# A change to a kernel

A Trainium2 kernel in Tile. Each change is traced through the code before it is run; then its result is given, and at the end why.

## The inputs

From the reference program:

~~~python
D_MODEL = 1024
BATCH = 1
SEQ = 256
DEPTH = 2
POOL_WINDOWS = (2, 4, 8, 16)
POOL_GROUPS = len(POOL_WINDOWS)
POOL_GROUP_DIM = D_MODEL // POOL_GROUPS
POOL_WIDTH = POOL_GROUPS * POOL_GROUP_DIM
ATTN_GROUPS = ((128, 1), (512, 4), (2048, 16))
HEADS_PER_GROUP = 4
N_HEADS = HEADS_PER_GROUP * len(ATTN_GROUPS)
HEAD_DIM = D_MODEL // 8
ATTN_WIDTH = N_HEADS * HEAD_DIM
ATTN_OUT = HEADS_PER_GROUP * HEAD_DIM
Q_BLOCK = 64
NEG_INF = -1e30
N_BUCKETS = 32
MAX_DISTANCE = 1024
D_FF = ((8 * D_MODEL // 3 + 255) // 256) * 256
CONV_WIDTH = 3
EPS = 1e-6
SPLITS = [int(s) for s in np.cumsum([POOL_WIDTH, ATTN_WIDTH, ATTN_WIDTH, ATTN_WIDTH, D_MODEL])]
IN_WIDTH = POOL_WIDTH + 3 * ATTN_WIDTH + 2 * D_MODEL
kernel_name = "hybrid_pool_dilated_attn_convffn_encoder"
_drawn_inputs = setup_inputs
def setup_inputs(seed: int = 0) -> dict:
    key = jax.random.key(seed)
    ks = jax.random.split(key, 16)
    f32 = jnp.float32
    def nrm(k, shape, scale):
        return jax.random.normal(k, shape, f32) * scale
    return {
        "x": nrm(ks[0], (BATCH, SEQ, D_MODEL), 1.0),
        "w_in": nrm(ks[1], (DEPTH, D_MODEL, IN_WIDTH), D_MODEL ** -0.5),
        "w_pool": nrm(ks[2], (DEPTH, POOL_GROUPS, POOL_GROUP_DIM, POOL_GROUP_DIM), POOL_GROUP_DIM ** -0.5),
        "pool_scale": 1.0 + nrm(ks[3], (DEPTH, POOL_WIDTH), 0.02),
        "w_a": nrm(ks[4], (DEPTH, POOL_WIDTH, D_MODEL), POOL_WIDTH ** -0.5),
        "w_b": nrm(ks[5], (DEPTH, ATTN_OUT, D_MODEL), ATTN_OUT ** -0.5),
        "w_o": nrm(ks[6], (DEPTH, D_MODEL, D_MODEL), D_MODEL ** -0.5),
        "norm1": 1.0 + nrm(ks[7], (DEPTH, D_MODEL), 0.02),
        "norm2": 1.0 + nrm(ks[8], (DEPTH, D_MODEL), 0.02),
        "w_up": nrm(ks[9], (DEPTH, D_MODEL, 2 * D_FF), D_MODEL ** -0.5),
        "conv_w": nrm(ks[10], (DEPTH, CONV_WIDTH, D_FF), CONV_WIDTH ** -0.5),
        "conv_b": nrm(ks[11], (DEPTH, D_FF), 0.01),
        "w_down": nrm(ks[12], (DEPTH, D_FF, D_MODEL), D_FF ** -0.5),
        "rel_bias": nrm(ks[13], (N_BUCKETS, N_HEADS), 0.2),
        "norm_f": 1.0 + nrm(ks[14], (D_MODEL,), 0.02),
    }
def setup_inputs(seed=0):
    import zlib
    import numpy as np
    out = dict(_drawn_inputs(seed))
    spreads = {}
    factors = {'pool_scale': 4.464,
     'norm1': 3.899,
     'norm2': 2.82,
     'conv_b': 8.0,
     'rel_bias': 3.55,
     'norm_f': 2.887}
    for name, (base, spread) in spreads.items():
        noise = np.random.default_rng([zlib.crc32(name.encode()), seed]).standard_normal(out[name].shape)
        drawn = base * np.exp(spread * noise) if base else spread * noise
        out[name] = __import__('jax').numpy.asarray(drawn.astype(out[name].dtype))
    for name, factor in factors.items():
        out[name] = (out[name] * factor).astype(out[name].dtype)
    return out
~~~

## The kernel

This version passes the check below. Parts that the changes do not touch are left out, as marked.

~~~python
from contextlib import ExitStack
import numpy as np
import concourse.bass as bass
import concourse.tile as tile
from concourse import mybir
from concourse._compat import with_exitstack
from concourse.masks import make_identity
F32 = mybir.dt.float32
F32R = mybir.dt.float32r
AF = mybir.ActivationFunctionType
ALU = mybir.AluOpType
AX = mybir.AxisListType
P = 128
D = 1024
S = 256
DEPTH = 2
KD = D // P
HD = 128
HPG = 4
NG = 3
NH = HPG * NG
AW = NH * HD
DFF = 2816
NF = DFF // P
EPS = 1e-6
NEG = -(2.0**100)
WINDOWS = (2, 4, 8, 16)
PAD = 8
C_Q, C_K, C_V, C_GP, C_GA = 1024, 1024 + AW, 1024 + 2 * AW, 1024 + 3 * AW, 2048 + 3 * AW
NT = 5
WARM = (5, 1)
PAIRS = (0, 1)
POOLED = {15: 0, 17: 1, 19: 2, 21: 3}
ORDER = "a0 g0 v0 a1 g1 a2 g2 a3 g3 a4 g4 r5 d0 d1 d2 d3 d4"
RING = 16
TWOS = (16, 20, 24, 28, 32, 36, 39, 43, 47, 51, 55)
VISITS = {
# ... lines 38 to 40 left out
HALVES = (slice(0, 512), slice(512, D))
SEGMENTS = (HALVES, (slice(0, 512), slice(512, 768), slice(768, D)))
def _buckets(rel):
    n = -rel
    ret = (n < 0).astype(np.int32) * 16
    n = np.abs(n)
    large = 8 + (np.log(np.maximum(n, 1) / 8) / np.log(1024 / 8) * 8).astype(np.int32)
    large = np.minimum(large, 15)
    return (ret + np.where(n < 8, n, large)).astype(np.int32)
# ... lines 50 to 62 left out
def _edge_table():
    rows = []
    for w in WINDOWS:
        h = w // 2
        left = [w / (i + h) for i in range(h)]
        right = [w / (S - i + h) for i in range(S - h + 1, S)]
        rows.append(left + right + [1.0] * (16 - w + 1))
    return np.asarray(rows, np.float32).reshape(1, 64)
class Weights:
    RAW, BUFS, LOOK = 3, 5, 3
    def __init__(self, tc, pool, idle):
        self.tc, self.nc, self.pool, self.idle = tc, tc.nc, pool, idle
        self.loads, self.pieces = [], []
        self.n_loaded, self.n_split, self.n_got = 0, 0, 0
        self.raw, self.split = {}, {}
        self.live = set()
        self.behind, self.n_behind = (), 0
        self.n_scaled, self.gains = 0, None
        self.due = 0
    def add(self, src, shape, cuts, tag=None):
        n = len(self.loads)
        self.loads.append((src, shape, tag))
        return [(n, cut, c_shape) for cut, c_shape in cuts]
    def use(self, pieces, slots=()):
        slots = list(slots) + [None] * len(pieces)
        self.pieces += [p + (slot,) for p, slot in zip(pieces, slots)]
    def load(self, upto):
        while self.n_loaded < min(upto, len(self.loads)):
            src, shape, tag = self.loads[self.n_loaded]
            name = f"raw{self.n_loaded}"
            if tag is None:
                t = self.pool.tile([P, *shape], F32, tag="raw", bufs=self.RAW, name=name)
            else:
                t = self.idle.tile([P, *shape], F32, tag=tag, name=name)
            parts = [(t[:, :, j], one) for j, one in enumerate(src)] if type(src) is tuple else [(t, src)]
            for out, one in parts:
                self.nc.sync.dma_start(out=out, in_=one)
            self.raw[self.n_loaded] = t
            self.n_loaded += 1
    def load_by(self, n):
        src, shape, tag = self.loads[self.n_loaded]
        t = self.pool.tile([P, *shape], F32, tag="raw", bufs=self.RAW, name=f"raw{self.n_loaded}")
        self.raw[self.n_loaded] = t
        self.n_loaded += 1
        step = shape[0] // n
        for c in range(0, shape[0], step):
            self.nc.sync.dma_start(out=t[:, c : c + step], in_=src[:, c : c + step])
            yield
    def queue_behind(self, insts, n):
        self.behind, self.n_behind = insts, self.n_split + n
    def _split(self, upto):
# ... lines 114 to 116 left out
        while self.n_split < len(self.pieces):
            i = self.n_split
            n, cut, shape, slot = self.pieces[i]
            if i >= upto and (slot is None or i >= max(upto, first + 2) or i >= upto + 4 or i < 4):
                break
            if slot is None and len(self.live) == self.BUFS:
                break
            self.load(n + 1)
# ... lines 125 to 132 left out
    def open_next(self):
        nc, i = self.nc, self.n_split
        n, cut, shape, slot = self.pieces[i]
        if slot is None:
            self.live.add(i)
            h, l = (
                self.pool.tile([P, *shape], F32R, tag=tag, bufs=self.BUFS, name=f"{tag}{i}")
                for tag in ("wh", "wl")
            )
        else:
            tag, part, of = (*slot, 0, 1)[:3]
            if part == 0:
                self.shared = self.idle.tile([P, of, 2, *shape], F32R, tag=tag, name=f"{tag}{i}")
# ... lines 146 to 149 left out
        if i >= self.n_scaled:
            return [(
                lambda: nc.scalar.copy(out=h, in_=src),
                lambda: nc.vector.tensor_sub(out=l, in0=src, in1=h.bitcast(F32)),
            )]
        def scaled(j):
            k = (i * shape[0] + j) % KD
            g = self.gains[:, k : k + 1]
            return (
                lambda: nc.scalar.activation(h[:, j], src[:, j], AF.Copy, scale=g),
                lambda: nc.vector.scalar_tensor_tensor(
                    out=l[:, j], in0=src[:, j], scalar=g, in1=h[:, j].bitcast(F32),
                    op0=ALU.mult, op1=ALU.subtract,
                ),
            )
        return [scaled(j) for j in range(shape[0])]
    def get(self, look=LOOK):
        i = self.n_got
        self.n_got += 1
        self._split(i + 1 + look)
        return i, self.split[i]
    def ahead(self, n):
        self._split(self.n_got + n)
    def free(self, i):
        self.live.discard(i)
@with_exitstack
def encoder(ctx, tc, x, w_in, w_pool, pool_scale, w_a, w_b, w_o, norm1, norm2, w_up, conv_w,
            conv_b, w_down, rel_bias, norm_f, onehot, edges, out):
    nc = tc.nc
    const = ctx.enter_context(tc.tile_pool(name="const", bufs=1))
    wpool = ctx.enter_context(tc.tile_pool(name="weights", bufs=1))
    big = ctx.enter_context(tc.tile_pool(name="big", bufs=1))
    sm = ctx.enter_context(tc.tile_pool(name="small", bufs=2))
    acc = ctx.enter_context(tc.tile_pool(name="acc", bufs=4, space=bass.MemoryType.PSUM))
    mmp = ctx.enter_context(tc.tile_pool(name="mmp", bufs=4, space=bass.MemoryType.PSUM))
    dram = ctx.enter_context(tc.tile_pool(name="dram", bufs=1, space=bass.MemoryType.DRAM))
    W = Weights(tc, wpool, big)
    def cols(w, c0):
        src = w[:, c0 : c0 + 256].rearrange("(k p) c -> p k c", p=P)
        return W.add(
            src, (8, 256), [((lambda t, j=j: t[:, :, j * P : (j + 1) * P]), (8, P)) for j in (0, 1)]
        )
    def rows(w, r0, n=2, c0=0, width=1024, tag=None, pieces=2):
        src = w[r0 : r0 + n * P, c0 : c0 + width].rearrange("(k p) c -> p k c", p=P)
        h = n // pieces
        return W.add(
            src, (n, width), [((lambda t, j=j: t[:, j * h : (j + 1) * h, :]), (h, width)) for j in range(pieces)],
            tag,
        )
    for l in range(DEPTH):
        for g in range(2):
            c0 = C_V + g * 512
            slots = (("m2", 0, 2), ("m2", 1, 2), ("ybig",), ("at2",)) if g == 0 else ()
            for j in range(l > 0 and g == 0, 2):
                tag = "k1" if l == 0 and g == 1 and j == 0 else None
                W.use(rows(w_in[l], j * 512, 4, c0, 512, tag), slots[2 * j : 2 * j + 2])
        if l == 0:
            W.n_scaled = len(W.pieces)
        def half_of(w, c0, half, n):
            for j in range(n):
                W.use(rows(w, j * 512, 4, c0 + half.start, 512))
# ... lines 211 to 213 left out
            half_of(w_in[l], c0, HALVES[0], 2)
        for c in PAIRS:
            q = cols(w_in[l], C_Q + c * 256)
            k = cols(w_in[l], C_K + c * 256)
            if c == 0:
                pool = W.add(
                    w_pool[l].rearrange("g (k p) c -> p (g k) c", p=P), (8, 256),
                    [((lambda t, j=j: t[:, 4 * j : 4 * j + 4, :]), (4, 256)) for j in range(2)],
                )
                q.insert(1, pool[0])
                k.insert(1, pool[1])
            W.use(q + k)
        half_of(w_in[l], C_V + 1024, HALVES[0], 2)
        for half in HALVES:
            half_of(w_in[l], C_GP, half, 2)
        for half in HALVES:
            half_of(w_a[l], 0, half, 2)
            half_of(w_in[l], C_GA, half, 2)
            half_of(w_b[l], 0, half, 1)
        for c in range(4):
            W.use(rows(w_o[l], c * 256))
        slots = (("v1",), ("ybig",), ("at2",))
        for kind, n in ORDER.split():
            n = int(n)
            if kind == "v":
                if l + 1 < DEPTH:
                    W.use(rows(w_in[l + 1], 0, 4, C_V, 512), (("m2", 0, 2), ("m2", 1, 2)))
                continue
            for j in range(2):
                if kind == "d":
                    W.use(rows(w_down[l], (4 * n + 2 * j) * P))
                elif kind == "r":
                    src = w_up[l][j * 512 : (j + 1) * 512].rearrange("(k p) c -> p k c", p=P)
                    c0 = (4 * n * P, 4 * n * P + DFF)
                    W.use(
                        W.add(
                            tuple(src[:, :, c : c + 256] for c in c0), (4, 2, 256),
                            [
                                ((lambda t, j=j: t[:, 2 * j : 2 * j + 2].rearrange("p k h c -> p k (h c)")), (2, 512))
                                for j in (0, 1)
                            ],
                        )
                    )
                else:
                    p = rows(w_up[l], j * 512, 4, (kind == "g") * DFF + 4 * n * P, 512)
                    W.use(p, slots[2 * j : 2 * j + 2] if (kind, n) == ("a", 0) else ())
        W.use(rows(w_down[l], (NF - 2) * P))
    h = const.tile([P, 2, D], F32, name="h")
    xv = x[0].rearrange("(m t) d -> m t d", t=2)
    def gain(src):
        g = sm.tile([P, 2 * D], F32, tag="gain", bufs=1, name="gain")[:, 0:D]
        nc.sync.dma_start(out=g, in_=src.partition_broadcast(P))
        return g
    ident = const.tile([P, P], F32, name="ident")
    mhalf = const.tile([P, 1], F32, name="mhalf")
    gcol = const.tile([P, KD], F32, name="gcol")
    def begin():
        rows8 = sm.tile([KD, P], F32, tag="gain", bufs=1, name="grows")
        nc.scalar.dma_start(out=rows8, in_=norm1[0].rearrange("(k p) -> k p", p=P))
        first, second = W.load_by(4), W.load_by(2)
        def part_of_x(t, n):
            nc.sync.dma_start(out=h[:, t, HALVES[n]], in_=xv[:, t, HALVES[n]])
        part_of_x(0, 0)
        next(first)
        part_of_x(1, 0)
        for _ in range(3):
            next(first)
        part_of_x(0, 1)
        part_of_x(1, 1)
        for _ in range(2):
            next(second)
        W.load(4)
        ones = sm.tile([P, P], F32, tag="s", name="ones")
        nc.vector.memset(ones, 1.0)
        make_identity(nc, ident)
        nc.vector.memset(mhalf, -0.5)
        ps = mmp.tile([P, P], F32, tag="mm", name="gain_ps")
        warm(ps, ones, WARM[0])
        nc.tensor.transpose(ps[:, 0:KD], rows8, ident[:KD, :KD])
        nc.vector.tensor_copy(gcol, ps[:, 0:KD])
        ps = mmp.tile([P, P], F32, tag="mm", name="warm_ps")
        warm(ps, ones, WARM[1])
        return lambda n: warm(ps, ones, n)
    def warm(ps, a, n):
        for _ in range(n):
            nc.tensor.matmul(ps, a, a, start=True, stop=True)
    prm = const.tile([P, DEPTH, 96], F32, name="prm")
    hps = const.tile([P, DEPTH, 8], F32, name="hps")
    edge = const.tile([P, 4, 16], F32, name="edge")
    def load_params():
        nc.sync.dma_start(out=edge.rearrange("p a b -> p (a b)"), in_=edges[0].partition_broadcast(P))
        for l in range(DEPTH):
            rowst = sm.tile([96, P], F32, tag="s", name="prow")
            nc.sync.dma_start(out=rowst[0:66, :], in_=conv_w[l].rearrange("w (f p) -> (w f) p", p=P))
            nc.sync.dma_start(out=rowst[66:88, :], in_=conv_b[l].rearrange("(f p) -> f p", p=P))
            nc.sync.dma_start(out=rowst[88:96, :], in_=pool_scale[l].rearrange("(f p) -> f p", p=P))
            pt = mmp.tile([P, 512], F32, tag="mm", name="prm_ps")
            nc.tensor.transpose(pt[:, :96], rowst, ident[:96, :96])
            nc.vector.tensor_copy(prm[:, l, :], pt[:, :96])
            nc.vector.tensor_scalar_mul(hps[:, l, :], prm[:, l, 88:96], 0.5)
    bt = const.tile([P, HPG, NT * P], F32, name="bt")
    def load_bias():
        oh = big.tile([P, NT * 256], F32, tag="ybig", name="onehot_sb")
        nc.gpsimd.memset(oh, 0.0)
        rb = sm.tile([P, P], F32, tag="s", name="rb")
        nc.gpsimd.memset(rb, 0.0)
        for r in (0, 64):
            nc.sync.dma_start(out=oh[r : r + 33, :], in_=onehot)
            for g in range(NG):
                cc = slice(32 * g, 32 * g + HPG)
                nc.sync.dma_start(out=rb[r : r + 32, cc], in_=rel_bias[:, g * HPG : (g + 1) * HPG])
        for g in range(NG):
            nc.gpsimd.memset(rb[32:33, 32 * g : 32 * g + HPG], 1.0)
        rr = big.tile([P, P], F32R, tag="xn", name="rr")
        nc.vector.tensor_copy(rr, rb)
        nc.vector.tensor_sub(
            out=rr[64:96], in0=rb[64:96], in1=rr[64:96].bitcast(F32)
        )
        ohr = big.tile([P, NT * 256], F32R, tag="m2", name="onehot_r")
        nc.scalar.copy(out=ohr, in_=oh)
        return rr, ohr
    def build_bias(rr, ohr):
        fsb = big.tile([96, NT * 256], F32, tag="q1", name="fsb")
        for c0, groups in ((0, (0, 0)), (512, (0, 1)), (1024, (2,))):
            width = 256 * len(groups)
            ps = acc.tile([P, 512], F32, tag="acc", name="f_ps")
            nc.tensor.matmul(ps[:, :width], rr, ohr[:, c0 : c0 + width], start=True, stop=True)
            for j, g in enumerate(groups):
                cc = slice(j * 256, (j + 1) * 256)
                rows = slice(32 * g, 32 * g + HPG)
                nc.vector.tensor_copy(fsb[rows, c0 + j * 256 : c0 + (j + 1) * 256], ps[rows, cc])
            yield
        fd = dram.tile([1, HPG * NT * 256], F32, name="fd")
        fv = fd[0].rearrange("(h e) -> h e", h=HPG)
        for g, cc in enumerate((slice(0, 768), slice(768, 1024), slice(1024, 1280))):
            nc.gpsimd.dma_start(out=fv[:, cc], in_=fsb[32 * g : 32 * g + HPG, cc])
        for blk, kind in enumerate((2, 0, 1, 3, 4)):
            src = bass.AP(fd.tensor, fd.offset + kind * 256, [[1, P], [NT * 256, HPG], [1, P]])
            nc.gpsimd.dma_start(out=bt[:, :, blk * P : (blk + 1) * P], in_=src)
        yield
    def bias_of(t, hh):
        b = bt[:, hh, P - 1 :] if t else bt[:, hh, 2 * P - 1 :]
        (pstep, pn), _ = b.ap
        return bass.AP(b.tensor, b.offset, [[pstep, pn], [(2, 3)[t] * P, 2], [P, 2], [-1, P]])
    class Norm:
        def __init__(self, fin, ahead=None):
            self.fin, self.ahead = fin, ahead
            self.xn = big.tile([P, 2, D], F32, tag="xn", name="xn")
            self.ss = [sm.tile([P, 4], F32, tag="ss", name="ss") for _ in range(2)]
        def add(self, t, n, cc, ps=None):
            ss = self.ss[t]
            if ps is not None:
                nc.vector.tensor_add(out=h[:, t, cc], in0=ps, in1=h[:, t, cc])
            junk = sm.tile([P, 512], F32, tag="s", name="junk")
            nc.scalar.activation(
                junk[:, 0 : cc.stop - cc.start], h[:, t, cc], AF.Square, scale=D**-0.5,
                accum_out=ss[:, n : n + 1],
            )
            if self.ahead is not None:
                nc.vector.tensor_mul(out=self.xn[:, t, cc], in0=h[:, t, cc], in1=self.ahead[:, cc])
            if n == 0:
                nc.gpsimd.tensor_scalar_add(ss[:, 3:4], ss[:, 0:1], EPS)
            else:
                nc.gpsimd.tensor_add(out=ss[:, 3:4], in0=ss[:, 3:4], in1=ss[:, n : n + 1])
            if cc.stop == D:
                r = sm.tile([P, 1], F32, tag="rstd", name="rstd")
                nc.gpsimd.tensor_tensor(out=r, in0=ss[:, 3:4], in1=mhalf, op=ALU.pow)
                return lambda: self.fin(t, r, self.xn[:, t, :])
            return None
    def to_channels(x2, psum, g):
        tag = "acc" if psum is acc else "mm"
        def fin(t, r, xn):
            for n in range(4):
                cc = slice(n * 256, (n + 1) * 256)
                nc.vector.scalar_tensor_tensor(
                    out=xn[:, cc], in0=h[:, t, cc], scalar=r[:, 0:1], in1=g[:, cc],
                    op0=ALU.mult, op1=ALU.mult,
                )
            for n in range(2):
                pt = psum.tile([P, 4, P], F32, tag=tag, name="xt_ps")
                ks = slice(4 * n, 4 * n + 4)
                for k in range(4):
                    c0 = (4 * n + k) * P
                    nc.tensor.transpose(pt[:, k, :], xn[:, c0 : c0 + P], ident)
                oh, ol = (x2[:, ks, part, t, :] for part in (0, 1))
                last = [
                    nc.scalar.copy(out=oh, in_=pt),
                    nc.vector.tensor_sub(out=ol, in0=pt, in1=oh.bitcast(F32)),
                ]
                if n == 0:
                    yield
            if t == 1:
                W.queue_behind(last, 6)
        return fin
    def store(t, r, xn):
        ov = out[0].rearrange("(m t) d -> m t d", t=2)
        nc.vector.tensor_scalar_mul(xn[:, 0:512], xn[:, 0:512], r[:, 0:1])
        nc.sync.dma_start(out=ov[:, t, 0:512], in_=xn[:, 0:512])
        nc.scalar.mul(out=xn[:, 512:], in_=xn[:, 512:], mul=r[:, 0:1])
        nc.sync.dma_start(out=ov[:, t, 512:], in_=xn[:, 512:])
        yield
    later = []
    def flush():
        while later:
            later.pop(0)()
    def chunk_mm(ps, wh, wl, xh, xl, nk):
        for k in range(nk):
            nc.tensor.matmul(ps, wh(k), xh[:, k], start=(k == 0), stop=False)
            nc.tensor.matmul(ps, wh(k), xl[:, k], start=False, stop=False)
            nc.tensor.matmul(ps, wl(k), xh[:, k], start=False, stop=(k == nk - 1))
    def two_sums(ps, wh, wl, x2, nk):
        for k in range(nk):
            nc.tensor.matmul(ps, wh(k), x2[:, k], start=(k == 0), stop=False)
        for k in range(nk):
            nc.tensor.matmul(ps[:, 1], wl(k), x2[:, k, 0], start=False, stop=(k == nk - 1))
    def proj(x2):
        i, (wh, wl) = W.get()
        flush()
        ps = mmp.tile([P, 2, S], F32, tag="mm", name="proj_ps")
        two_sums(ps, lambda k: wh[:, k, :], lambda k: wl[:, k, :], x2, KD)
        W.free(i)
        return ps[:, 0], ps[:, 1]
    def halves(a):
        return a.rearrange("p (t m) -> p t m", t=2)
    def in_order(a):
        return a.rearrange("p (m t) -> p t m", t=2)
    def add_up(out, sums):
        nc.scalar.copy(out=out, in_=sums[1])
        nc.vector.tensor_add(out=out, in0=sums[0], in1=out)
    def row_mm(ps, ah, al, wh, wl, first, last):
        nc.tensor.matmul(ps, ah, wh, start=first, stop=False)
        nc.tensor.matmul(ps, ah, wl, start=False, stop=False)
        nc.tensor.matmul(ps, al, wh, start=False, stop=last)
    def residual_mm(parts, n, done, hold=4, fill=None, ahead=0):
        ps = [[acc.tile([P, 512], F32, tag="acc", name="res_ps") for _ in range(2)] for _ in range(2)]
        def one(part, ps_, t, cc, start, stop):
            ah, al, wh, wl = part
            row_mm(ps_, ah[:, t], al[:, t], wh[:, 0, cc], wl[:, 0, cc], start, stop)
        held = []
        for k in range(n):
            ah, al = parts(k)
            i, (wh, wl) = W.get(W.LOOK + ahead * (k >= n - hold - 2))
            flush()
            part = (ah, al, wh, wl)
            if k < n - hold:
                for t in range(2):
                    for c in range(2):
                        one(part, ps[t][c], t, slice(c * 512, c * 512 + 512), k == 0, False)
                W.free(i)
            else:
                held.append((i, part))
            yield
        then, half = None, None
        for t in range(2):
            for m, cc in enumerate(SEGMENTS[t]):
                c, c0 = divmod(cc.start, 512)
                res = ps[t][c][:, c0 : c0 + cc.stop - cc.start]
                if c0:
                    nc.vector.tensor_add(out=h[:, t, cc], in0=res, in1=h[:, t, cc])
                    res = mmp.tile([P, cc.stop - cc.start], F32, tag="mm", name="res2_ps")
                for j, (i, part) in enumerate(held):
                    one(part, res, t, cc, c0 != 0 and j == 0, j == hold - 1)
                if half:
                    run(half)
                    half = None
                if then and m:
                    half = then()
                    next(half)
                    then = None
                then = done(t, m, cc, res) or then
        if half:
            run(half)
        rest = fill() if fill else None
        half = then()
        next(half)
        if rest:
            rest()
        run(half)
        for i, _ in held:
            W.free(i)
    def run(gen):
        for _ in gen:
            pass
    def keep_order(engines=("PE", "Activation", "DVE")):
        traced = nc.cur_bb.bb.instructions
        first = traced[-1]
        yield
        start = next(k for k in reversed(range(len(traced))) if traced[k] is first) + 1
        before = {}
        for i in traced[start:]:
            e = i.engine.name
            if e in engines:
                if e in before:
                    info = mybir.DependencyInfo(mybir.DependencyClass.NoSync, mybir.DependencyReason.DATA)
                    tc.add_manual_dep(i, before[e].name, info, reason="source order")
                before[e] = i
    def v_tile():
        return acc.tile([P, 512], F32, tag="acc", name="v_ps")
    def v_sum(ps, x2, t, n, piece, of=4):
        _, (wh, wl) = piece
        passes = [(0, wh, 0), (0, wl, 0), (1, wh, 0), (0, wh, 1), (0, wl, 1), (1, wh, 1)]
        for m, (part, w, j) in enumerate(passes):
            nc.tensor.matmul(
                ps, x2[:, 2 * n + j, part, t, :], w[:, j, :], start=(n + m == 0),
                stop=(n == of - 1 and m == 5),
            )
    def by_rows(x2, of, visit=None, look=W.LOOK):
        ps = [mmp.tile([P, 512], F32, tag="mm", name="rows_ps") for _ in range(2)]
        for n in range(of):
            piece = W.get(look)
            flush()
            for t in range(2):
                v_sum(ps[t], x2, t, n, piece, of)
            W.free(piece[0])
            if visit:
                visit()
        return ps
    def cross(out, in_, after=0):
        for _ in range(after):
            yield
        for i in range(4):
            for j in range(4):
                a, b = slice(32 * i, 32 * i + 32), slice(32 * j, 32 * j + 32)
                nc.sync.dma_start(out=out[b, i], in_=in_[a, j])
            yield
    def blocks_in_order(a):
        return a.rearrange("p (i r t) -> p t i r", i=4, t=2)
    def turn_rows(out, ps):
        for t in range(2):
            nc.vector.transpose(
                out=out[:, :, t].rearrange("p j c r -> p c j r"),
                in_=ps[t].rearrange("p (c j r) -> p c j r", c=4, j=4),
            )
    def blocks(out, in_):
        for i in range(4):
            for j in range(4):
                a, b = slice(32 * i, 32 * i + 32), slice(32 * j, 32 * j + 32)
                nc.vector.transpose(out=out[b, :, :, a], in_=in_[a, :, :, b])
                yield
    def two_parts(tag, name):
        return big.tile([P, KD, 2, 2, P], F32R, tag=tag, name=name)
    def begin_values_of_x():
        more = begin()
        W.gains = gcol
        raw_x = [
            big.tile([P, KD, 2, P], F32R, tag=tag, name=name) for tag, name in (("xn", "xuh"), ("q1", "xul"))
        ]
        xuh, xul = raw_x
        ss = [sm.tile([P, 4], F32, tag="ss", name="ss") for _ in range(2)]
        rs = [sm.tile([P, 1], F32, tag="rstd", name="rstd") for _ in range(2)]
        def turn_x(t, c0, n=4):
            ks = slice(c0, c0 + n)
            pt = mmp.tile([P, n, P], F32, tag="mm", name="xt_ps")
            for k in range(n):
                nc.tensor.transpose(pt[:, k, :], h[:, t, (c0 + k) * P : (c0 + k + 1) * P], ident)
            def keep():
                nc.scalar.copy(out=xuh[:, ks, t, :], in_=pt)
                nc.vector.tensor_sub(out=xul[:, ks, t, :], in0=pt, in1=xuh[:, ks, t, :].bitcast(F32))
            return keep
        def square(t, n):
            cc = HALVES[n]
            junk = sm.tile([P, 512], F32, tag="s", name="junk")
            if n == 0:
                nc.scalar.activation(
                    junk, h[:, t, cc], AF.Square, scale=D**-0.5, accum_out=ss[t][:, n : n + 1]
                )
            else:
                nc.vector.scalar_tensor_tensor(
                    out=junk, in0=h[:, t, cc], scalar=1.0 / D, in1=h[:, t, cc],
                    op0=ALU.mult, op1=ALU.mult, accum_out=ss[t][:, n : n + 1],
                )
            if n == 0:
                nc.gpsimd.tensor_scalar_add(ss[t][:, 3:4], ss[t][:, 0:1], EPS)
            else:
                nc.gpsimd.tensor_add(out=ss[t][:, 3:4], in0=ss[t][:, 3:4], in1=ss[t][:, 1:2])
                return nc.gpsimd.tensor_tensor(out=rs[t], in0=ss[t][:, 3:4], in1=mhalf, op=ALU.pow)
        def whole(n, tag):
            ks = slice(4 * n, 4 * n + 4)
            f = big.tile([P, 4, 2, P], F32, tag=tag, name="xu")
            nc.vector.tensor_add(out=f, in0=xuh[:, ks].bitcast(F32), in1=xul[:, ks].bitcast(F32))
            return f
        ps = [v_tile() for _ in range(2)]
        chunks, pieces = {}, []
        def split(k):
            if k % 2 == 0:
                pieces.append(W.n_split)
                chunks[k], chunks[k + 1] = W.open_next()
            return chunks[k]
        def product(t, k, kind):
            wh, wl = W.split[pieces[k // 2]]
            a, w = {"hh": (xuh, wh), "lh": (xul, wh), "hl": (xuh, wl)}[kind]
            first = k == 0 and kind == "hh"
            last = k == KD - 1 and kind == ("lh" if t else "hl")
            return nc.tensor.matmul(ps[t], a[:, k, t, :], w[:, k % 2, :], start=first, stop=last)
        def both(k):
            hi, lo = split(k)
            hi()
            return lo()
        def products(*steps):
            for t, k, kinds in steps:
                for kind in kinds:
                    last = product(t, k, kind)
            return last
# ... lines 617 to 656 left out
    def first_values(rs, raw_x, fs, done, pe, keep_values):
        xuh, xul = raw_x
        x2 = two_parts("x", "x2")
        rows = mmp.tile([P, 2, P], F32, tag="mm", name="r_ps")
# ... lines 661 to 663 left out
        for k in range(0, KD, 2):
            f = fs[k // 4][:, k % 4 : k % 4 + 2]
            for j in range(2):
                nc.vector.scalar_tensor_tensor(
                    out=f[:, j], in0=f[:, j], scalar=gcol[:, k + j : k + j + 1], in1=rows,
                    op0=ALU.mult, op1=ALU.mult,
                )
            oh, ol = (x2[:, k : k + 2, part] for part in (0, 1))
# ... lines 672 to 674 left out
        for g in range(2):
# ... lines 676 to 679 left out
            for t in range(2):
                for n, (_, (wh, wl)) in enumerate(held):
                    for j in range(2):
                        k = 2 * n + j
                        for m, (a, w) in enumerate(((xuh, wh), (xuh, wl), (xul, wh))):
                            nc.tensor.matmul(
                                ps[t], a[:, k, t, :], w[:, j, :], start=(k + m == 0),
                                stop=(k == KD - 1 and m == 2),
                            )
            for i, _ in held:
                W.free(i)
        return x2
    for l in range(DEPTH):
        vh = big.tile([P, 2, 512], F32R, tag="v0", name="vh")
        vl = big.tile([P, 2, 512], F32R, tag="gates", name="vl")
        v = big.tile([P, 2, 2 * 512], F32, tag="v1", name="v")
        def keep_values(t, g, ps, r=None):
            out = v[:, t, (g - 1) * 512 : g * 512] if g else vh[:, t]
            if r is None:
                nc.scalar.copy(out=out, in_=ps)
                if g == 0:
                    nc.vector.tensor_sub(out=vl[:, t], in0=ps, in1=vh[:, t].bitcast(F32))
            else:
                nc.scalar.mul(out=out, in_=ps, mul=r[t][:, 0:1])
                if g == 0:
                    nc.vector.scalar_tensor_tensor(
                        out=vl[:, t], in0=ps, scalar=r[t][:, 0:1], in1=vh[:, t].bitcast(F32),
                        op0=ALU.mult, op1=ALU.subtract,
                    )
        if l == 0:
# ... lines 710 to 725 left out
        if l == 0:
            load_params()
            with tc.issue_after(W.behind[1].ins):
                bias = build_bias(*load_bias())
        plh = big.tile([P, KD, 2, P], F32R, tag="ybig", name="plh")
        pll = big.tile([P, KD, 2, P], F32R, tag="at2", name="pll")
        pooled = {}
        def pool(gi):
            w = WINDOWS[gi]
            n, c = divmod(2 * gi, 4)
            u = sm.tile([P, 2, S + 2 * PAD], F32, tag="u", name="u")
# ... lines 737 to 743 left out
            while sh < w:
                nxt = sm.tile([P, 2, S + 2 * PAD], F32, tag="us", name="us")
# ... lines 746 to 760 left out
            pd = sm.tile([P, 2, S], F32, tag="us", name="pd")
            nc.vector.scalar_tensor_tensor(
                out=pd, in0=cur[:, :, o : o + S], scalar=1.0 / w, in1=u[:, :, PAD : PAD + S],
                op0=ALU.mult, op1=ALU.subtract,
            )
            ph, pl = plh[:, 2 * gi : 2 * gi + 2], pll[:, 2 * gi : 2 * gi + 2]
# ... lines 767 to 772 left out
        def two_sets(rows, turned, visit, each=False):
            for n in range(2):
                ps = by_rows(x2, 4, visit)
                def evict(n=n, ps=ps):
                    turn_rows(rows[:, :, n], ps)
                    if each:
                        crossing.append(cross(turned[:, :, n], rows[:, :, n]))
                    elif n:
                        crossing.append(cross(turned, rows))
                later.append(evict)
            return turned.rearrange("p i n t c r -> p n c t i r")
        def pair(tag, name, pool=big, **more):
            return pool.tile([P, 4, 2, 2, 4, 32], F32, tag=tag, name=name, **more)
        count, crossing, pooling = 0, [], []
        def early():
            nonlocal count
            count += 1
            if l == 0:
                next(bias, None)
            if crossing and next(crossing[0], "end") == "end":
                crossing.pop(0)
            if count in POOLED:
                pooling.append(pool(POOLED[count]))
            for one in pooling:
                next(one, None)
        ordered = keep_order()
        if l:
            next(ordered)
        both = big.tile([P, 2, 4, 2, 2, 4, 32], F32, tag="m2", name="u2")
        u2 = two_sets(both[:, 0], both[:, 1], early)
        if l == 0:
            next(ordered)
        qk1 = two_sets(pair("xn", "qk1_rows"), pair("q1", "qk1"), early)
        qk2 = two_sets(pair("gain", "qk2_rows", sm, bufs=1), pair("k1", "qk2"), early)
        def pool_out(po2):
            for j in range(2):
                i, (wh, wl) = W.get()
                for gg in range(2):
                    ph, pl = pooled[2 * j + gg]
                    for oc in range(2):
                        ps = acc.tile([P, 2, P], F32, tag="acc", name="pool_ps")
                        cc = slice(oc * P, (oc + 1) * P)
                        chunk_mm(
                            ps, lambda k: wh[:, 2 * gg + k, cc], lambda k: wl[:, 2 * gg + k, cc], ph, pl, 2
                        )
                        c = 4 * j + 2 * gg + oc
                        def evict(c=c, ps=ps):
                            sc = hps[:, l, c : c + 1]
                            nc.scalar.activation(po2[:, c, 0], ps, AF.Copy, scale=sc)
                            nc.vector.scalar_tensor_tensor(
                                out=po2[:, c, 1], in0=ps, scalar=sc, in1=po2[:, c, 0].bitcast(F32),
                                op0=ALU.mult, op1=ALU.subtract,
                            )
                        later.append(evict)
# ... lines 827 to 829 left out
        qh = big.tile([P, HPG, 2, P], F32R, tag="q0", name="qh")
        kh = big.tile([P, HPG, 2, P], F32R, tag="k0", name="kh")
        probs, sums, ptiles, split = {}, {}, {}, {}
        def score(hh, t):
            if t == 0:
                probs[hh] = sm.tile([P, 2, 512], F32, tag="s", name="probs")
                sums[hh] = [sm.tile([P, 2], F32, tag=tag, name=tag) for tag in ("nm", "z", "rz")]
            ps = acc.tile([P, 512], F32, tag="acc", name="s_ps")
# ... lines 838 to 847 left out
            def evict():
                s = probs[hh][:, t]
                nc.vector.tensor_add(
                    out=s.rearrange("p (a b c) -> p a b c", a=2, b=2),
                    in0=ps.rearrange("p (a b c) -> p a b c", a=2, b=2), in1=bias_of(t, hh),
                )
                nc.vector.tensor_reduce(
                    out=sums[hh][0][:, t : t + 1], in_=s, axis=AX.X, op=ALU.max, negate=True
                )
            later.append(evict)
        def expo(hh):
            nm, z, _ = sums[hh]
            for t in range(2):
                p, one = probs[hh][:, t], slice(t, t + 1)
                nc.scalar.activation(p, p, AF.Exp, bias=nm[:, one], accum_out=z[:, one])
        def norm(hh):
            _, z, rz = sums[hh]
            nc.vector.reciprocal(rz, z)
            for t in range(2):
                p = probs[hh][:, t]
                nc.vector.tensor_scalar(
                    out=p, in0=p, scalar1=rz[:, t : t + 1], scalar2=0.5, op0=ALU.mult, op1=ALU.mult
                )
        def turn(hh):
            pair, e = divmod(hh, 2)
            if e == 0:
                if pair:
                    rows = big.tile([P, 4, 2, 2, 4, 32], F32, tag="k1", name="rows")
                else:
                    rows = sm.tile([P, 4, 2, 2, 4, 32], F32, tag="gain", bufs=1, name="rows")
                pt = big.tile([P, 4, 2, 2, 4, 32], F32, tag=("ybig", "xn")[pair], name="pt")
# ... lines 879 to 886 left out
        def parts(hh):
            pair, e = divmod(hh, 2)
            pt = ptiles[pair][1][:, :, e].rearrange("p i t c r -> p c t i r")
            pth = sm.tile([P, 2, 2, P], F32R, tag="us", name="pth")
            ptl = sm.tile([P, 2, 2, P], F32R, tag="us", name="ptl")
            for c in range(2):
                hi, lo = (a[:, c].rearrange("p t (i r) -> p t i r", i=4) for a in (pth, ptl))
                nc.scalar.copy(out=hi, in_=pt[:, c])
                def rest(lo=lo, hi=hi, c=c):
                    nc.vector.tensor_sub(out=lo, in0=pt[:, c], in1=hi.bitcast(F32))
                later.append(rest)
            split[hh] = pth, ptl, pt[:, 2:4]
        def weigh(hh):
            pth, ptl, pt = split.pop(hh)
            ps = acc.tile([P, 2, P], F32, tag="acc", name="o_ps")
# ... lines 902 to 905 left out
            for g in (1, 2):
                hd = (g - 1) * HPG + hh
                for t in range(2):
                    nc.tensor.matmul(
                        ps[:, t, :], v[:, t, hd * P : (hd + 1) * P], pt[:, g - 1, t, :],
                        start=False, stop=(g == 2 and t == 1),
                    )
            if not at2:
                at2.append(big.tile([P, HPG, 2, 2, P], F32R, tag="at2", name="at2"))
            oh, ol = at2[0][:, hh, 0], at2[0][:, hh, 1]
            def evict():
                nc.scalar.copy(out=oh, in_=ps)
                nc.vector.tensor_sub(out=ol, in0=ps, in1=oh.bitcast(F32))
# ... lines 919 to 923 left out
        for hh, at in enumerate(VISITS["score"]):
# ... lines 925 to 927 left out
        def scaled_queries():
            q = big.tile([P, HPG, 2, P], F32, tag="at2", name="q")
            free = qk1.rearrange("p n c t i r -> p i n t c r")[:, :, 0].rearrange("p h t c r -> p h t (c r)")
            for qk, a in ((qk1, q), (qk2, free)):
                for hh in range(HPG):
                    o = a[:, hh].rearrange("p t (i r) -> p t i r", i=4)
                    nc.scalar.mul(out=o, in_=qk[:, 0, hh], mul=HD**-0.5)
                    yield
                keys.append((a, qk[:, 1]))
        at2 = []
        def step():
            if crossing and next(crossing[0], "end") == "end":
                crossing.pop(0)
            for f, *at in visits.pop(0):
                f(*at)
        qkl = big.tile([P, 2, HPG, 2, P], F32R, tag="xn", name="qkl")
# ... lines 944 to 947 left out
        for c in PAIRS:
            for n in range(4):
# ... lines 950 to 955 left out
                def evict(hi=hi, lo=lo, hd=hd, scale=scale, src=src, rest=rest):
                    nc.scalar.mul(out=hi[:, hd], in_=src, mul=scale)
                    nc.vector.scalar_tensor_tensor(
                        out=lo[:, hd], in0=src, scalar=scale, in1=hi[:, hd].bitcast(F32),
                        op0=ALU.mult, op1=ALU.subtract,
                    )
                    nc.vector.scalar_tensor_tensor(
                        out=lo[:, hd], in0=rest, scalar=scale, in1=lo[:, hd].bitcast(F32),
                        op0=ALU.mult, op1=ALU.add,
                    )
                later.append(evict)
                if 4 * c + n < 6:
                    early()
                if c:
                    for _ in range(4):
                        next(scaling, None)
                if 4 * c + n >= 6:
                    step()
        run(scaling)
        ps = by_rows(x2, 4, step)
        def keep(ps=ps):
            for t in range(2):
                keep_values(t, 2, ps[t])
        later.append(keep)
        pa = []
        def tanh_of(cc, ps):
            if not pa:
                pa.append(big.tile([P, 2, D], F32, tag="q1", name="pa"))
            for t in range(2):
                nc.scalar.activation(pa[0][:, t, cc], ps[t], AF.Tanh, scale=0.5)
        for n, cc in enumerate(HALVES):
            ps = by_rows(x2, 4, step)
            later.append(lambda cc=cc, ps=ps: tanh_of(cc, ps))
        def merged(n, cc, visit):
            th = {}
            def by_branch(ps):
                for t in range(2):
                    p = pa[0][:, t, cc]
                    nc.vector.scalar_tensor_tensor(
                        out=p, in0=p, scalar=1.0, in1=ps[t], op0=ALU.add, op1=ALU.mult
                    )
            def gates(ps):
                th[0] = big.tile([P, 2, 512], F32, tag=("q0", "k0")[n], name="th")
                for t in range(2):
                    nc.scalar.activation(th[0][:, t], ps[t], AF.Tanh, scale=0.5)
            def together(ps):
                for t in range(2):
                    p = th[0][:, t]
                    nc.vector.scalar_tensor_tensor(
                        out=p, in0=p, scalar=1.0, in1=ps[t], op0=ALU.add, op1=ALU.mult
                    )
                    nc.vector.tensor_add(out=p, in0=p, in1=pa[0][:, t, cc])
            for a, of, what in ((po2, 4, by_branch), (x2, 4, gates), (at2, 2, together)):
                if a is x2 and n:
                    two = big.tile([P, 2, KD, 2, P], F32R, tag="m2", name="m2")
                    m2.extend((two[:, 0], two[:, 1]))
                ps = by_rows(a[0] if a is at2 else a, of, visit)
                later.append(lambda what=what, ps=ps: what(ps))
            return th
        def keep_merged(c0, t, m):
            hi, lo = (a[:, c0 : c0 + 4, t] for a in m2)
            if len(m.ap) == 4:
                hi, lo = (a.rearrange("p c (i r) -> p c i r", i=4) for a in (hi, lo))
            nc.scalar.copy(out=hi, in_=m)
            nc.vector.tensor_sub(out=lo, in0=m, in1=hi.bitcast(F32))
        m2 = []
        th = merged(0, HALVES[0], step)
        assert not any(visits) and not crossing
        next(ordered, None)
        g2 = gain(norm2[l])
        way = big.tile([P, 2, 4, 2, 4, 32], F32, tag="k1", name="way")
        def turn_half(th=th):
            nc.vector.transpose(
                out=way[:, 0].rearrange("p j t c r -> p (t c) j r"),
                in_=th[0].rearrange("p t (c j r) -> p (t c) j r", c=4, j=4),
            )
        later.append(turn_half)
        def first_half():
            yield from cross(way[:, 1], way[:, 0])
            for _ in range(2):
                yield
            for t in range(2):
                yield
                keep_merged(0, t, way[:, 1, :, t].rearrange("p i c r -> p c i r"))
        first = first_half()
        th = merged(1, HALVES[1], lambda: next(first, None))
        x2 = two_parts("x", "x2")
        norm = Norm(to_channels(x2, acc, g2))
        entry = []
        def begin_mlp():
            ps, held = v_tile(), [W.get() for _ in range(4)]
            for n in range(3):
                v_sum(ps, x2, 0, n, held[n])
            entry.extend((held, ps))
            return lambda: v_sum(ps, x2, 0, 3, held[3])
        out_mm = residual_mm(lambda k: (m2[0][:, k], m2[1][:, k]), KD, norm.add, fill=begin_mlp)
        for t in range(2):
            next(out_mm)
            pt = mmp.tile([P, 4, P], F32, tag="mm", name="mt_ps")
# ... lines 1055 to 1059 left out
        acth, actl = (
            [
                big.tile([P, n, 2, P], F32R, tag=tag, name=f"act{tag}")
# ... lines 1063 to 1068 left out
        def turn_up(kind, n, ps):
            if kind != "g":
                pair[:] = (
                    big.tile([P, 4, 2, 2, 4, 32], F32, tag=tags[n % 2], name=name)
                    for tags, name in ((("at2", "ybig"), "up_rows"), (("xn", "v1"), "up_turned"))
                )
            rows, out = (a[:, :, int(kind == "g")] for a in pair)
# ... lines 1076 to 1081 left out
        def rows_of(f):
            n, c = divmod(f, 4)
            return (turned["r", n][:, j + c] if n == 5 else turned[k, n][:, c] for k, j in (("a", 0), ("g", 2)))
        def two_up(f):
            a = sm.tile([P, 2, S], F32, tag="u", name="a")
            yg = sm.tile([P, 4, S], F32, tag="s", name="yg")
            for j in range(2):
# ... lines 1089 to 1091 left out
                nc.scalar.copy(out=blocks_in_order(aj), in_=av)
                nc.scalar.activation(y, aj, AF.Identity, bias=b, scale=w1)
                nc.vector.scalar_tensor_tensor(
                    out=y[:, 1:], in0=aj[:, : S - 1], scalar=w0, in1=y[:, 1:], op0=ALU.mult, op1=ALU.add
                )
                nc.vector.scalar_tensor_tensor(
                    out=y[:, : S - 1], in0=aj[:, 1:], scalar=w2, in1=y[:, : S - 1],
                    op0=ALU.mult, op1=ALU.add,
                )
            yield
            c = float(np.sqrt(2.0 / np.pi))
            y, g = yg[:, 0:2], yg[:, 2:4]
            y2 = sm.tile([P, 2, S], F32, tag="us", name="y2")
            nc.scalar.activation(y2, y, AF.Square, scale=float(np.sqrt(0.044715)))
            nc.vector.scalar_tensor_tensor(
                out=y2, in0=y2, scalar=1.0, in1=y, op0=ALU.add, op1=ALU.mult
            )
            yield
            nc.scalar.activation(y2, y2, AF.Tanh, scale=c)
            nc.vector.scalar_tensor_tensor(
                out=y2, in0=y2, scalar=1.0, in1=y, op0=ALU.add, op1=ALU.mult
            )
            for j in range(2):
# ... lines 1115 to 1124 left out
            nc.vector.scalar_tensor_tensor(
                out=al, in0=g, scalar=0.5, in1=ah.bitcast(F32), op0=ALU.mult, op1=ALU.subtract
            )
            for j in range(2):
# ... lines 1129 to 1132 left out
        def begin_values():
            ps, held = v_tile(), late["pieces"] + [W.get() for _ in range(2)]
            for n in range(3):
                v_sum(ps, x2, 0, n, held[n])
            begun.extend((held, ps))
            return lambda: v_sum(ps, x2, 0, 3, held[3])
        down = residual_mm(
            lambda k: acts[k], NF, lambda *a: late["norm"].add(*a),
            fill=begin_values if l + 1 < DEPTH else None, ahead=3,
        )
        count, twos, open_two = 0, [], []
        def unit():
            nonlocal count
            count += 1
            if crossing and next(crossing[0], "end") == "end":
                crossing.pop(0)
            if count in TWOS:
                open_two.append(two_up(2 * len(twos)))
                twos.append(count)
            for two in open_two:
                next(two, None)
        ordered = keep_order()
        next(ordered)
        for kind, n in ORDER.split():
# ... lines 1157 to 1165 left out
            if (kind, n) == ("a", "0"):
                held, ps = entry
                ps = [ps, v_tile()]
                for k in range(4):
                    W.ahead(k + 1)
                    v_sum(ps[1], x2, 1, k, held[k])
                    unit()
# ... lines 1173 to 1177 left out
            turn_up(kind, n, ps)
        next(ordered, None)
        assert 2 * len(twos) == NF and not crossing
        if l + 1 < DEPTH:
            x2 = two_parts("x", "x2")
# ... lines 1183 to 1186 left out
_INS = ['x', 'w_in', 'w_pool', 'pool_scale', 'w_a', 'w_b', 'w_o', 'norm1', 'norm2', 'w_up', 'conv_w',
        'conv_b', 'w_down', 'rel_bias', 'norm_f']
_OUTS = [((1, S, D), 'float32')]
def kernel(**inputs):
# ... lines 1191 to 1197 left out
    for name, a in given.items():
        arrays[f"in_{name}_dram"] = a
        args.append(
            nc.dram_tensor(f"in_{name}_dram", a.shape, mybir.dt.from_np(a.dtype), kind="ExternalInput").ap()
        )
    for i, (shape, dtype) in enumerate(_OUTS):
        dt = mybir.dt.from_np(np.dtype(dtype))
        args.append(nc.dram_tensor(f"out_{i}_dram", shape, dt, kind="ExternalOutput").ap())
# ... lines 1206 to 1211 left out
~~~

## The check

Each version is built for the chip and then run in the instruction-level simulator with its race detector on. The run must end, and the outputs must be finite and agree with the reference within bounds. A version can fail by a data race, a semaphore race, a deadlock, NaN or inf, wrong values, a read of memory that it has not written, or a refusal by the build. The simulator fills memory that was never written with NaN and refuses most reads of bytes that still belong to an earlier tile. Tile gives a tile its slot at its first write; tiles of one tag take their slots in the order in which the code first writes them, while other ready work may be reordered; a deadlock over slots is found when the kernel is built. The race detector takes semaphore waits and drains, with what follows from them, as order. Queue order serves between TensorE's matmuls and transposes, except in the row-tile case below; on another engine it does not order a compute instruction's write after an earlier compute instruction's read, whatever the distance. It also counts as data races, when nothing orders them, two engines on one PSUM bank and 32-partition quadrant, reads included; two matmuls from different row tiles of one tiling mode into one bank and quadrant; and two Pool instructions in which different Q7 cores both read or both write the same 16 partitions, the cores being counted from each operand's start partition. A wait on an engine's compute instruction covers its earlier compute instructions. Most reads of SBUF or PSUM bytes last written under another tensor's name are refused, padding included.

## Change 1, to the kernel above

~~~diff
--- before.py
+++ after.py
@@ -371,6 +371,8 @@
             )
             if self.ahead is not None:
                 nc.vector.tensor_mul(out=self.xn[:, t, cc], in0=h[:, t, cc], in1=self.ahead[:, cc])
+            if cc.stop == D and self.ahead is not None:
+                return lambda: self.fin(t, self.by_root(ss, n), self.xn[:, t, :])
             if n == 0:
                 nc.gpsimd.tensor_scalar_add(ss[:, 3:4], ss[:, 0:1], EPS)
             else:
@@ -380,6 +382,19 @@
                 nc.gpsimd.tensor_tensor(out=r, in0=ss[:, 3:4], in1=mhalf, op=ALU.pow)
                 return lambda: self.fin(t, r, self.xn[:, t, :])
             return None
+        def by_root(self, ss, n):
+            r = sm.tile([P, 4], F32, tag="root", name="root")
+            nc.scalar.activation(r[:, 0:1], ss[:, n : n + 1], AF.Sqrt, bias=ss[:, 3:4])
+            nc.vector.tensor_add(out=r[:, 1:2], in0=ss[:, 3:4], in1=ss[:, n : n + 1])
+            nc.vector.reciprocal(r[:, 2:3], r[:, 0:1])
+            nc.vector.scalar_tensor_tensor(
+                out=r[:, 3:4], in0=r[:, 2:3], scalar=r[:, 2:3], in1=r[:, 1:2], op0=ALU.mult, op1=ALU.mult
+            )
+            nc.vector.tensor_scalar(
+                out=r[:, 3:4], in0=r[:, 3:4], scalar1=-0.5, scalar2=1.5, op0=ALU.mult, op1=ALU.add
+            )
+            nc.vector.tensor_mul(out=r[:, 1:2], in0=r[:, 2:3], in1=r[:, 3:4])
+            return r[:, 1:2]
     def to_channels(x2, psum, g):
         tag = "acc" if psum is acc else "mm"
         def fin(t, r, xn):
~~~

### Trace

**Step 1. The hunks.**
- Hunk 1, in `Norm.add`: when `cc.stop == D and self.ahead is not None`, an early `return lambda: self.fin(t, self.by_root(ss, n), self.xn[:, t, :])`. It skips the last Pool add into `ss[:, 3:4]`, the `rstd` tile and the Pool `pow`. It touches the tile `ss` [P,4] and `self.xn`.
- Hunk 2: a new method `by_root`. It uses tag `root` in pool `sm` (bufs 2), a [P,4] F32 tile, with one ScalarE `Sqrt` and five VectorE instructions on [P,1] columns. It touches no PSUM and writes no semaphore by hand.

**Step 2. Which sums reach the root?** Is a partial square sum lost now that the last Pool add is skipped? `SEGMENTS` gives t=0 two segments (0:512, 512:1024) and t=1 three (0:512, 512:768, 768:1024).
- t=0, n=0: Square writes `ss[:, 0]`, and Pool writes `ss3 = ss0 + EPS`.
- t=0, n=1: `cc.stop` is 1024, so the early return comes after Square wrote `ss[:, 1]`. The root uses `ss1 + ss3 = ss0 + ss1 + EPS`.
- t=1, n=0: `ss3 = ss0 + EPS`.
- t=1, n=1: `cc.stop` is 768, so the Pool branch runs and `ss3 += ss1`.
- t=1, n=2: the early return; the root uses `ss2 + ss3`, which is all three sums plus EPS.

Each Square carries `scale=D**-0.5`, so the total is the mean square. Nothing is counted twice or dropped.

**Step 3. Late binding.** The lambda runs well after `add` returns; could `n`, `t` or `ss` have moved? They are locals of one call of `add`, and the next call makes new ones. For t=0, `residual_mm` holds `then` through t=1, m=0 (`if then and m` is false there), because `done` returns None and `or then` keeps it. At t=1, m=1 `half = then()` runs `by_root` on the t=0 tile with n=1, then `then = None`. At m=1 `done` returns None, since 768 is not D. At m=2 it returns the t=1 lambda, which the final `half = then()` calls with n=2. One call occurs per t.

**Step 4. The arithmetic.** Let v be the total.
- `r0 = Sqrt(ss_n + ss3)`: ACTIVATE computes func(scale*in + bias) with scale 1, giving about sqrt(v).
- `r1 = v`, `r2 = 1/r0`.
- `r3 = (r2*r2)*r1`, about 1; then `r3 = -0.5*r3 + 1.5`.
- `r1 = r2*r3`.

This is one Newton step for v^-1/2. With a relative error e in r2, r3 is 1 - e - e²/2 and the product's error is about 1.5e². A loose Sqrt table (the Trainium skill's ScalarE page gives sqrt a generation budget of 65536 ULP and 58 measured) is about 8e-3 at worst, which leaves about 1e-4 at that worst and far below it at the measured figure. v is a mean square plus 1e-6, so it is positive. No NaN or division by zero arises.

**Step 5. Who writes each byte first?** `ss[:, n]` comes from the accumulator output of Square in the same call of `add`. `ss[:, 3]` comes from Pool at n=0. In `r`, column 0 is written by Sqrt before the reciprocal, column 1 by the add before its read, column 2 by the reciprocal, and column 3 by the first three-operand instruction before `tensor_scalar` reads it. The returned `r[:, 1:2]` is rewritten last by `tensor_mul`. No column is read unwritten.

**Step 6. Ordering of the chain.** Sqrt reads an accumulator result made on the same engine, and the VectorE instructions read one another's [P,1] results as scalars. The Trainium skill's VectorE page warns that such a same-engine read can be stale without a semaphore. None of this is inside a critical section, and every operand is a pool-tile access, so Tile's history records the dependencies. The earlier Pool read of `ss[:, n:n+1]` shows that accumulator outputs are operands Tile sees.

The sharp spot is the column reuse: does the final write of `r[:, 1:2]` race the earlier read of it as `in1` on the same engine? The read is in the instruction that writes r3; `tensor_scalar` must wait for r3, and `tensor_mul` reads the rewritten r3 and must wait for that in turn. A wait on a compute instruction covers the engine's earlier compute instructions, so the read is finished before the overwrite. The earlier write of column 1 by the add precedes them likewise. The in-place `tensor_scalar` has identical input and output patterns, not a shifted overlap.

**Step 7. The consumers.** Is `r` still the shape `store` wants? `store` uses `r[:, 0:1]`; `r` is now an access pattern [P,1] rather than a tile, and slicing it again gives its only column, as `g[:, cc]` does on the pattern that `gain` returns. VectorE's multiply and `nc.scalar.mul` take it as a per-partition F32 pointer. `to_channels` also takes `r[:, 0:1]`, so either consumer would work. The construction of `late["norm"]` is left out; where `ahead` is None the old path with `pow` remains whole. `self.xn` was multiplied by `ahead` before the return, so the last segment still has its gain.

**Step 8. Legality.** ScalarE with in and bias as [P,1] SBUF F32: the bias may be a per-partition pointer. `Sqrt` is not among the two functions that the ScalarE page flags as inaccurate (Rsqrt, Reciprocal). The table switch is inserted by the build. All VectorE operands are F32 in SBUF and start at partition 0, so no quadrants differ. No low-precision accumulation appears. `sm`, `AF` and `ALU` are in scope from the enclosing function and module.

**Step 9. Slots and order.** `root` has two slots and two tiles, so neither call waits for the other's release. `ss` is held a little longer by new readers, but each Norm has its two. Can a manual order edge oppose a data dependency? `keep_order` follows trace order, and each producer is traced before its consumer. By trace order, Sqrt for t=0 comes after Square of t=1's first segment and before that of its second, and nothing it needs is later. No cycle forms.

**Step 10. Space.** The printed tags are near the limit, so bytes per partition:
- const: 8192+512+32+32+768+64+256+10240 = 20096.
- sm: gain 8192, s 8192, u 4352, us 4352, six small tags' share 64+64+192 = 25408 in all.
- weights: 24576+40960 = 65536.
- big, printed tags: xn, q1, ybig, at2, k1, v1 at 8192; m2 and x at 16384; v0, gates, q0, k0 at 4096 = 98304.

The sum is 209344 against about 212992. `root` adds 2 slots of 32 bytes, 64 in all, giving 209408. Tags in left-out lines cannot be added, but the slack of about 3.6 KB takes 64 bytes.

**Step 11. Weighing.** No step left a fault. The riskiest new access is the overwrite of `r[:, 1:2]` after its read on the same engine; it is closed by the chain through `r[:, 3:4]`, which `nc.vector.tensor_mul(out=r[:, 1:2], in0=r[:, 2:3], in1=r[:, 3:4])` must wait for. The remaining doubt is the unprinted construction of the final norm and the unformed space total. The forecast is a pass.

Verdict before the run: it passes the check (chance of passing: 92 in 100).

### Result

The version passed the check.

## Why change 1 passed

A near version deadlocked:

~~~text
DeadlockException: Deadlock detected!
Tile r_7447 (needed by I-7449, InstTensorTensor from kernel.py::388) is waiting for a slot of tag 'ss' of pool 'small' (bufs=2); all of that tag's slots are held by ss_7383, ss_7384.
If the tiles on a line above must be live at the same time, raise bufs= for their tag or give some of them another tag.
  line 1221, in kernel: with tile.TileContext(nc) as tc:
~~~

From that version to this one:

~~~diff
--- before.py
+++ after.py
@@ -384,5 +384,5 @@
             return None
         def by_root(self, ss, n):
-            r = sm.tile([P, 4], F32, tag="ss", name="r")
+            r = sm.tile([P, 4], F32, tag="root", name="root")
             nc.scalar.activation(r[:, 0:1], ss[:, n : n + 1], AF.Sqrt, bias=ss[:, 3:4])
             nc.vector.tensor_add(out=r[:, 1:2], in0=ss[:, 3:4], in1=ss[:, n : n + 1])
~~~

The place most easily broken was the slot for the new statistic tile. In `Norm`, `self.ss` takes two tiles of tag `ss` in pool `small` with `bufs=2`, so both slots are taken. `by_root` must read `ss[:, n : n + 1]` and `ss[:, 3:4]` while it writes `r`. The line that keeps this legal is `r = sm.tile([P, 4], F32, tag="root", name="root")`: the tile draws on slots of its own, two for the two calls.

The near version gave `r` the tag `ss`. The message says `r_7447`, needed by an `InstTensorTensor`, waits for a slot of `ss` while `ss_7383` and `ss_7384` hold both. The first call's `ss` is freed only after `nc.vector.tensor_add(out=r[:, 1:2], in0=ss[:, 3:4], ...)` and the `Sqrt` have read it, and both need `r` first. The other `ss` ends in the later `by_root` call, which needs an `r` of its own. So no slot can be released: a tile cannot wait for a slot whose holder is released by an instruction that writes that tile. That rule follows from the code and the message; the message names the tiles and, by line 388, the `tensor_add` that needs `r`, but not what would release the slots. Nothing was built, so nothing would reach a chip.

The arithmetic is sound too: `ss[:, 3:4]` plus `ss[:, n : n + 1]` is the whole sum, and one Newton step corrects the root.

The trace in hindsight. The deciding step is 9: "`root` has two slots and two tiles, so neither call waits for the other's release." It is true, but it did not say that tag `ss` would have had no slot to give, and step 11 named the rewrite of `r[:, 1:2]` as the riskiest access instead; step 6 closes that rewrite soundly.

One false count. Step 10: "six small tags' share 64+64+192". The printed ones are five: `ss`, `rstd`, `nm`, `z`, `rz`; the 320 bytes and the total of 25408 stand.

Steps 7 and 10 left open the left-out construction of the final norm and the unseen tags. The pass settles both for the build and the simulator; a chip run is not run.

To carry over. When a helper creates a new tile while reading others of the same pool, count the live tiles of its tag against `bufs`: if the readers that release the held slots also write the new tile, the tag must have a spare slot or the new tile its own tag.
